# A change to a kernel

A Trainium2 kernel in Tile. Each change is traced through the code before it is run; then its result is given, and at the end why.

## The inputs

From the reference program:

~~~python
D_MODEL = 2048
BATCH = 1
SEQ = 256
DEPTH = 1
N_HEADS = 8
HEAD_DIM = 128
V_HEAD_DIM = 2 * HEAD_DIM
QK_WIDTH = N_HEADS * 2 * HEAD_DIM
ATTN_WIDTH = N_HEADS * V_HEAD_DIM
ROPE_THETA = 10000.0
Q_BLOCK = 128
SUBLN_EPS = 1e-5
LAMBDA_STD = 0.1
CONV_CH = D_MODEL
CONV_WIDTH = 31
LN_EPS = 1e-5
D_FF = 4 * D_MODEL
NORM_EPS = 1e-6
NEG_INF = -1e30
IN_WIDTH = 2 * QK_WIDTH + ATTN_WIDTH + 2 * CONV_CH + 2 * D_MODEL
SPLITS = (QK_WIDTH, 2 * QK_WIDTH, 2 * QK_WIDTH + ATTN_WIDTH,
          2 * QK_WIDTH + ATTN_WIDTH + 2 * CONV_CH,
          2 * QK_WIDTH + ATTN_WIDTH + 2 * CONV_CH + D_MODEL)
kernel_name = 'hybrid_diffattn_conformer_gated'
_first_inputs = setup_inputs
_narrow_inputs = setup_inputs
~~~

The reference program's inputs, by name, type and shape:

~~~text
x: float32 [1, 256, 2048]
pre_mix_gain: float32 [1, 2048]
w_in: float32 [1, 2048, 14336]
lambda_q1: float32 [1, 128]
lambda_k1: float32 [1, 128]
lambda_q2: float32 [1, 128]
lambda_k2: float32 [1, 128]
subln_gain: float32 [1, 256]
glu_bias: float32 [1, 4096]
dw_kernel: float32 [1, 31, 2048]
dw_bias: float32 [1, 2048]
conv_ln_gain: float32 [1, 2048]
conv_ln_bias: float32 [1, 2048]
w_conv_out: float32 [1, 2048, 2048]
b_conv_out: float32 [1, 2048]
w_out: float32 [1, 2048, 2048]
post_mix_gain: float32 [1, 2048]
pre_ff_gain: float32 [1, 2048]
w_ff1: float32 [1, 2048, 8192]
w_ff2: float32 [1, 8192, 2048]
post_ff_gain: float32 [1, 2048]
~~~

## The kernel

This version passes the check below.

~~~python
import math
from contextlib import ExitStack
import numpy as np
import concourse.bass as bass
import concourse.tile as tile
from concourse import mybir
from concourse.masks import make_identity
from concourse._compat import with_exitstack
F32 = mybir.dt.float32
F32R = mybir.dt.float32r
AF = mybir.ActivationFunctionType
ALU = mybir.AluOpType
AX = mybir.AxisListType
PSUM = bass.MemoryType.PSUM
P = 128
S = 256
NT = S // P
D = 2048
KT = D // P
NH = 8
HD = 128
VD = 256
CW = 31
DFF = 8192
CHUNK = 2048
NB = D // 512
SUBLN_EPS = 1e-5
LN_EPS = 1e-5
NORM_EPS = 1e-6
LAM_INIT = 0.8 - 0.6 * math.exp(0.0)
SCALE = HD ** -0.5
NEG_INF = -1e30
NQ = 4
WBUFS = 3
CONV_LATE = 4000
CHAIN = 400
CHAINS = 2
WARM = 27
AHEAD = 3
LAG = 4
V_PRE, V_GV, V_GG, V_DWB, V_LNG, V_LNB, V_FF, V_DW = 0, 1, 2, 3, 4, 5, 6, 7
NV = V_DW + CW
@with_exitstack
def tile_layer(ctx, tc, x, vecs, lams, rope_t, subln, b_conv, post_mix, post_ff,
               w_q, w_k, w_v, w_cv, w_cg, w_ga, w_gc, w_co, w_o, w_f1, w_f2, out):
    nc = tc.nc
    const = ctx.enter_context(tc.tile_pool(name="const", bufs=1))
    rawp = ctx.enter_context(tc.tile_pool(name="rawp", bufs=3))
    whp = ctx.enter_context(tc.tile_pool(name="whp", bufs=WBUFS))
    wlp = ctx.enter_context(tc.tile_pool(name="wlp", bufs=WBUFS))
    actp = ctx.enter_context(tc.tile_pool(name="actp", bufs=9))
    psm = ctx.enter_context(tc.tile_pool(name="psm", bufs=2, space=PSUM))
    psx = ctx.enter_context(tc.tile_pool(name="psx", bufs=1, space=PSUM))
    order = []
    for ct in range(KT):
        order += [w_cv[ct], w_cg[ct]]
    for g in range(NH // 2):
        for h in (2 * g, 2 * g + 1):
            order += [w_q[2 * h], w_q[2 * h + 1], w_k[2 * h], w_k[2 * h + 1]]
        order += [w_v[g, kc] for kc in range(4)]
    for w in (w_ga, w_gc, w_co, w_o):
        order += [w[n, kc] for n in range(NB) for kc in range(4)]
    order_len_before_ff = len(order)
    for q in range(NQ):
        order += [w_f1[q * KT + ct] for ct in range(KT)]
        order += [w_f2[n, q * 4 + kc] for n in range(NB) for kc in range(4)]
    n_mix = order_len_before_ff
    queue = []
    state = {"next": 0, "live": 0}
    def fill(pinned=False):
        while state["live"] < WBUFS and state["next"] < len(order):
            i = state["next"]
            raw = rawp.tile([P, CHUNK], F32, name="raw")
            wh = whp.tile([P, CHUNK], F32R, name="wh")
            wl = wlp.tile([P, CHUNK], F32R, name="wl")
            pieces = 4 if n_mix <= i < n_mix + 3 else 1
            w = CHUNK // pieces
            for j in range(pieces):
                sl = slice(j * w, (j + 1) * w)
                nc.sync.dma_start(raw[:, sl], order[i][:, sl])
                a = nc.scalar.copy(wh[:, sl], raw[:, sl])
                b = nc.vector.tensor_sub(wl[:, sl], raw[:, sl], wh[:, sl].bitcast(F32))
                if pinned:
                    tc.keep_in_program_order(a)
                    tc.keep_in_program_order(b)
            queue.append((wh, wl))
            state["next"] += 1
            state["live"] += 1
    def take():
        if not queue:
            fill()
        return queue.pop(0)
    def done(refill=True):
        state["live"] -= 1
        if refill:
            fill()
    class Act:
        def __init__(self, pool, name):
            self.tiles = [None] * (KT // 2)
            self.pool, self.name = pool, name
        def pair(self, j):
            if self.tiles[j] is None:
                self.tiles[j] = self.pool.tile([P, 2, 2 * S], F32R, name=self.name)
            return self.tiles[j]
        def hi(self, k, a=0, b=S):
            return self.pair(k // 2)[:, k % 2, a:b]
        def both(self, k):
            return self.pair(k // 2)[:, k % 2]
        def lo(self, k, a=0, b=S):
            return self.pair(k // 2)[:, k % 2, S + a:S + b]
        def put_pair(self, j, src):
            t = self.pair(j)
            nc.scalar.copy(t[:, :, 0:S], src)
            nc.vector.tensor_sub(t[:, :, S:], src, t[:, :, 0:S].bitcast(F32))
        def put(self, k, src):
            nc.scalar.copy(self.hi(k), src)
            nc.vector.tensor_sub(self.lo(k), src, self.hi(k).bitcast(F32))
        def put_gain(self, k, src, gain):
            a = nc.scalar.activation(self.hi(k), src, AF.Copy, scale=gain)
            b = nc.vector.scalar_tensor_tensor(self.lo(k), src, gain, self.hi(k).bitcast(F32),
                                               op0=ALU.mult, op1=ALU.subtract)
            return a, b
    def new_ps():
        return psm.tile([P, 2, 512], F32, name="ps")
    def ws_k(ps, wt, acts, k, pinned=False):
        wh, wl = wt
        sl = slice(k * P, (k + 1) * P)
        a = nc.tensor.matmul(ps, wh[:, sl], acts.both(k), start=(k == 0), stop=False)
        if pinned:
            tc.keep_in_program_order(a)
        b = nc.tensor.matmul(ps[:, S:], wl[:, sl], acts.hi(k), start=False, stop=(k == KT - 1))
        if pinned:
            tc.keep_in_program_order(b)
    def ws_pair(acts, together=False):
        ps = new_ps()
        if together:
            wts = [take(), take()]
            for k in range(KT // 2):
                for j in range(2):
                    ws_k(ps[:, j], wts[j], acts, k)
            for j in range(2):
                for k in range(KT // 2, KT):
                    ws_k(ps[:, j], wts[j], acts, k)
                done()
        else:
            for j in range(2):
                wt = take()
                for k in range(KT):
                    ws_k(ps[:, j], wt, acts, k)
                done()
        return ps
    def ws_sum(dst, ps):
        nc.scalar.copy(dst, ps[:, :, S:])
        nc.vector.tensor_tensor(dst, dst, ps[:, :, 0:S], op=ALU.add)
    def as_part(ps, wt, acts, kc, t):
        wh, wl = wt
        for kk in range(4):
            k = kc * 4 + kk
            sl = slice(kk * 512, (kk + 1) * 512)
            a, b = t * P, (t + 1) * P
            nc.tensor.matmul(ps, acts.hi(k, a, b), wh[:, sl], start=(k == 0), stop=False)
            nc.tensor.matmul(ps, acts.hi(k, a, b), wl[:, sl], start=False, stop=False)
            nc.tensor.matmul(ps, acts.lo(k, a, b), wh[:, sl], start=False, stop=(k == KT - 1))
    def as_block(acts, stagger=False, apart=False):
        ps = new_ps()
        pss = [ps[:, 0], aux_ps()] if apart else [ps[:, t] for t in range(NT)]
        for kc in range(2 if stagger else 4):
            wt = take()
            for t in range(NT):
                as_part(pss[t], wt, acts, kc, t)
            done(refill=not (apart and kc == 3))
        if stagger:
            wts = [take(), take()]
            for t in range(NT):
                for j in range(2):
                    as_part(pss[t], wts[j], acts, 2 + j, t)
            done()
            done()
        return pss
    def rsqrt(dst, src, eps_tile, scale=1.0):
        nc.scalar.activation(dst, src, AF.Sqrt, bias=eps_tile, scale=scale)
        nc.vector.reciprocal(dst, dst)
    XT = ["s0", "s1", "t", "o"]
    xi = [0]
    def aux_ps():
        tag = XT[xi[0] % 4]
        xi[0] += 1
        return psx.tile([P, 512], F32, name="aux", tag=tag)
    pin = tc.keep_in_program_order
    x_r = x.rearrange("(t p) d -> p t d", p=P)
    xst = ExitStack()
    xsp = xst.enter_context(tc.tile_pool(name="xsp", bufs=1))
    x_sb = xsp.tile([P, NT, D], F32, name="x_sb")
    for j in range(4):
        for t in range(NT):
            nc.sync.dma_start(x_sb[:, t, j * 512:(j + 1) * 512], x_r[:, t, j * 512:(j + 1) * 512])
    epsn = const.tile([P, 1], F32, name="epsn")
    nc.vector.memset(epsn, NORM_EPS)
    warm = const.tile([P, 1], F32, name="warm")
    nc.scalar.activation(warm, epsn, AF.Sqrt)
    ident = const.tile([P, P], F32, name="ident")
    make_identity(nc, ident)
    ones = const.tile([P, P], F32, name="ones")
    nc.vector.memset(ones, 1.0)
    epss = const.tile([P, 1], F32, name="epss")
    nc.vector.memset(epss, SUBLN_EPS)
    epsl = const.tile([P, 1], F32, name="epsl")
    nc.vector.memset(epsl, LN_EPS)
    mask = const.tile([P, S], F32, name="mask")
    nc.gpsimd.memset(mask, 0.0)
    nc.gpsimd.affine_select(mask[:, P:S], mask[:, P:S], pattern=[[-1, P]], compare_op=ALU.is_ge,
                            fill=NEG_INF, base=0, channel_multiplier=1)
    for i in range(WARM):
        pin(nc.tensor.matmul(aux_ps()[:, 0:P], ident, ident, start=True, stop=True))
    lead = [(rawp.tile([P, CHUNK], F32, name="raw"), whp.tile([P, CHUNK], F32R, name="wh"),
             wlp.tile([P, CHUNK], F32R, name="wl")) for i in range(3)]
    state["next"] = state["live"] = 3
    def lead_load(i, j):
        sl = slice(j * 512, (j + 1) * 512)
        pin(nc.sync.dma_start(lead[i][0][:, sl], order[i][:, sl]))
    def lead_hi(i, a, b):
        raw, wh, wl = lead[i]
        pin(nc.scalar.copy(wh[:, a:b], raw[:, a:b]))
    def lead_lo(i, a, b, eng):
        raw, wh, wl = lead[i]
        pin(eng.tensor_sub(wl[:, a:b], raw[:, a:b], wh[:, a:b].bitcast(F32)))
    lead_load(0, 0)
    vec = const.tile([P, KT, NV], F32, name="vec")
    pin(nc.sync.dma_start(vec, vecs))
    lead_load(1, 0)
    for j in range(1, 4):
        lead_load(0, j)
        lead_load(1, j)
    for j in range(4):
        lead_load(2, j)
    def vcol(ct, r):
        return vec[:, ct, r:r + 1]
    ss = const.tile([P, NT, 5], F32, name="ss")
    rr = const.tile([P, NT], F32, name="rr")
    xs = xsp.tile([P, NT, D], F32, name="xs")
    for j in range(4):
        for t in range(NT):
            a, b = j * 512, (j + 1) * 512
            if j == 3:
                b = a + 256
            if t == 0 or j == 3:
                sa = slice(b, b + 256) if j == 3 else slice(a, b)
                c = 4 if j == 3 else j
                pin(nc.scalar.activation(xs[:, t, sa], x_sb[:, t, sa], AF.Square, accum_out=ss[:, t, c:c + 1]))
            if t == 1 or j == 3:
                pin(nc.vector.tensor_tensor_reduce(xs[:, t, a:b], x_sb[:, t, a:b], x_sb[:, t, a:b], 1.0, 0.0,
                                                   op0=ALU.mult, op1=ALU.add, accum_out=ss[:, t, j:j + 1]))
    nc.vector.tensor_reduce(rr, ss, axis=AX.X, op=ALU.add)
    rsqrt(rr, rr, epsn, 1.0 / D)
    ua = Act(actp, "act")
    def scale_x(t, a, b):
        pin(nc.vector.tensor_scalar(xs[:, t, a:b], x_sb[:, t, a:b], rr[:, t:t + 1], None, op0=ALU.mult))
    turned = {}
    def turn(k):
        turned[k] = aux_ps()[:, 0:S]
        for t in range(NT):
            pin(nc.tensor.transpose(turned[k][:, t * P:(t + 1) * P], xs[:, t, k * P:(k + 1) * P], ident))
    lead_ps = new_ps()
    def lead_mm(i, k):
        ws_k(lead_ps[:, i], lead[i][1:], ua, k, pinned=True)
    for t in range(NT):
        scale_x(t, 0, P)
    lead_hi(0, 0, 512)
    lead_lo(0, 0, P, nc.vector)
    for t in range(NT):
        scale_x(t, P, 512)
    for k in range(AHEAD):
        turn(k)
    for k in range(KT):
        j, i = divmod(k, 4)
        for ins in ua.put_gain(k, turned[k], vcol(k, V_PRE)):
            pin(ins)
        if i == 0:
            lead_hi(1, j * 512, (j + 1) * 512)
            lead_lo(1, j * 512, (j + 1) * 512, nc.gpsimd)
        if k == 0:
            lead_lo(0, P, 512, nc.vector)
        if i < 2 and j < 3:
            scale_x(i, (j + 1) * 512, (j + 2) * 512)
        if i == 2 and j < 3:
            lead_hi(0, (j + 1) * 512, (j + 2) * 512)
        if i == 3 and j < 3:
            lead_lo(0, (j + 1) * 512, (j + 2) * 512, nc.vector)
        if j == 3:
            lead_hi(2, i * 512, (i + 1) * 512)
            lead_lo(2, i * 512, (i + 1) * 512, nc.gpsimd)
        lead_mm(0, k)
        if k + AHEAD < KT:
            turn(k + AHEAD)
        if k >= LAG:
            lead_mm(1, k - LAG)
    queue.append(lead[2][1:])
    done()
    for k in range(KT - LAG, KT):
        lead_mm(1, k)
    done()
    xst.close()
    rope_sb = const.tile([P, 2, S], F32, name="rope_sb")
    tc.keep_in_program_order(nc.sync.dma_start(rope_sb, rope_t))
    sub8 = const.tile([P, VD], F32, name="sub8")
    tc.keep_in_program_order(nc.sync.dma_start(sub8, subln.partition_broadcast(P)))
    lam_in = const.tile([P, 4, HD], F32, name="lam_in")
    tc.keep_in_program_order(nc.sync.dma_start(lam_in, lams.partition_broadcast(P)))
    mid = ExitStack()
    osb_p = mid.enter_context(tc.tile_pool(name="osb_p", bufs=1))
    o_sb = osb_p.tile([P, NT, D], F32, name="o_sb")
    oss = const.tile([P, NT, NH], F32, name="oss")
    cpool = mid.enter_context(tc.tile_pool(name="cpool", bufs=KT))
    lnp = mid.enter_context(tc.tile_pool(name="lnp", bufs=1))
    tmpp = mid.enter_context(tc.tile_pool(name="tmpp", bufs=2))
    y_all = lnp.tile([P, KT, S], F32, name="y_all")
    acc1 = lnp.tile([P, S], F32, name="acc1")
    acc2 = lnp.tile([P, S], F32, name="acc2")
    order_only = mybir.DependencyInfo(mybir.DependencyClass.NoSync, mybir.DependencyReason.DATA)
    tails = []
    def conv(ct, c):
        y = y_all[:, ct]
        with tc.high_priority(offset=-CONV_LATE):
            first = nc.vector.tensor_scalar(y, c[:, 0:S], vcol(ct, V_DW), vcol(ct, V_DWB), op0=ALU.mult, op1=ALU.add)
            if ct >= CHAINS:
                tc.add_manual_dep(first.ins, tails[ct - CHAINS].name, order_only, reason="few filters at a time")
            for j in range(1, CW):
                i = nc.vector.scalar_tensor_tensor(y, c[:, j:j + S], vcol(ct, V_DW + j), y, op0=ALU.mult, op1=ALU.add)
            tails.append(i.ins)
            if ct == 0:
                nc.vector.tensor_copy(acc1, y)
            else:
                nc.vector.tensor_tensor(acc1, acc1, y, op=ALU.add)
    for ct in range(KT):
        ps = ws_pair(ua) if ct else lead_ps
        z = tmpp.tile([P, 2, S], F32, name="z")
        ws_sum(z, ps)
        nc.scalar.activation(z[:, 1], z[:, 1], AF.Sigmoid, bias=vcol(ct, V_GG))
        c = cpool.tile([P, CW - 1 + S], F32, name="c")
        nc.gpsimd.memset(c[:, 0:CW - 1], 0.0)
        nc.vector.scalar_tensor_tensor(c[:, CW - 1:], z[:, 0], vcol(ct, V_GV), z[:, 1], op0=ALU.add, op1=ALU.mult)
        conv(ct, c)
    att = ExitStack()
    qkp = att.enter_context(tc.tile_pool(name="qkp", bufs=2))
    atp = att.enter_context(tc.tile_pool(name="atp", bufs=2))
    lam_s = const.tile([P, 4], F32, name="lam_s")
    lam_p = tmpp.tile([P, S], F32, name="sq").rearrange("p (a d) -> p a d", a=2)
    nc.vector.tensor_tensor(lam_p, lam_in[:, 0:4:2], lam_in[:, 1:4:2], op=ALU.mult)
    nc.vector.tensor_reduce(lam_s[:, 0:2], lam_p, axis=AX.X, op=ALU.add)
    tc.keep_in_program_order(nc.scalar.activation(lam_s[:, 0:2], lam_s[:, 0:2], AF.Exp))
    nc.vector.tensor_tensor(lam_s[:, 2:3], lam_s[:, 1:2], lam_s[:, 0:1], op=ALU.subtract)
    nlam = const.tile([P, 1], F32, name="nlam")
    nc.vector.tensor_scalar(nlam, lam_s[:, 2:3], -LAM_INIT, None, op0=ALU.add)
    nc.vector.tensor_scalar(sub8, sub8, 1.0 - LAM_INIT, None, op0=ALU.mult)
    def rope(dst):
        ps = ws_pair(ua)
        z = tmpp.tile([P, 2, S], F32, name="z")
        ws_sum(z, ps)
        sw = atp.tile([P, 2, S], F32, name="sw", bufs=1)
        nc.scalar.copy(sw[0:64], z[64:128])
        nc.scalar.copy(sw[64:128], z[0:64])
        nc.vector.tensor_tensor(z, z, rope_sb[:, 0:1].to_broadcast([P, 2, S]), op=ALU.mult)
        nc.vector.tensor_tensor(sw, sw, rope_sb[:, 1:2].to_broadcast([P, 2, S]), op=ALU.mult)
        nc.vector.tensor_tensor(dst, z, sw, op=ALU.add)
    def attend(h, qT, kT, v, vo):
        s0 = psx.tile([P, 512], F32, name="s0", tag="s0")
        s1 = psx.tile([P, 512], F32, name="s1", tag="s1")
        pr = atp.tile([P, 2, 3 * P], F32, name="pr")
        mx = atp.tile([P, 4], F32, name="mx")
        sm = atp.tile([P, 4], F32, name="sm")
        for m in range(2):
            a0 = s0[:, m * P:(m + 1) * P]
            a1 = s1[:, m * S:(m + 1) * S]
            nc.tensor.matmul(a0, qT[:, m, 0:P], kT[:, m, 0:P], start=True, stop=True)
            nc.tensor.matmul(a1, qT[:, m, P:S], kT[:, m, :], start=True, stop=True)
            nc.vector.tensor_tensor_reduce(pr[:, m, 0:P], a0, mask[:, P:S], 1.0, NEG_INF,
                                           op0=ALU.add, op1=ALU.max, accum_out=mx[:, 2 * m:2 * m + 1])
            nc.vector.tensor_tensor_reduce(pr[:, m, P:3 * P], a1, mask, 1.0, NEG_INF,
                                           op0=ALU.add, op1=ALU.max, accum_out=mx[:, 2 * m + 1:2 * m + 2])
        nc.vector.tensor_scalar(mx, mx, -SCALE, None, op0=ALU.mult)
        for m in range(2):
            for q, sl in ((0, slice(0, P)), (1, slice(P, 3 * P))):
                c = 2 * m + q
                nc.scalar.activation(pr[:, m, sl], pr[:, m, sl], AF.Exp, scale=SCALE, bias=mx[:, c:c + 1],
                                     accum_out=sm[:, c:c + 1])
        nc.vector.reciprocal(sm, sm)
        nc.vector.tensor_scalar(sm[:, 2:4], sm[:, 2:4], nlam, None, op0=ALU.mult)
        aa = atp.tile([P, 3 * P], F32, name="aa")
        for q, sl in ((0, slice(0, P)), (1, slice(P, 3 * P))):
            nc.scalar.activation(pr[:, 1, sl], pr[:, 1, sl], AF.Copy, scale=sm[:, 2 + q:3 + q])
            nc.vector.scalar_tensor_tensor(aa[:, sl], pr[:, 0, sl], sm[:, q:q + 1], pr[:, 1, sl],
                                           op0=ALU.mult, op1=ALU.add)
        pt = psx.tile([P, 512], F32, name="pt", tag="t")[:, 0:3 * P]
        for i in range(3):
            nc.tensor.transpose(pt[:, i * P:(i + 1) * P], aa[:, i * P:(i + 1) * P], ident)
        aT = atp.tile([P, 3 * P], F32, name="aT")
        nc.scalar.copy(aT, pt)
        po = psx.tile([P, 512], F32, name="po", tag="o").rearrange("p (t e) -> p t e", t=NT)
        nc.tensor.matmul(po[:, 0], aT[:, 0:P], v[:, 0, vo:vo + VD], start=True, stop=True)
        nc.tensor.matmul(po[:, 1], aT[:, P:2 * P], v[:, 0, vo:vo + VD], start=True, stop=False)
        nc.tensor.matmul(po[:, 1], aT[:, 2 * P:3 * P], v[:, 1, vo:vo + VD], start=False, stop=True)
        for t in range(NT):
            sq = tmpp.tile([P, VD], F32, name="sq")
            nc.scalar.activation(sq, po[:, t], AF.Square, scale=1.0 / math.sqrt(VD),
                                 accum_out=oss[:, t, h:h + 1])
        nc.vector.tensor_tensor(o_sb[:, :, h * VD:(h + 1) * VD], po,
                                sub8.unsqueeze(1).to_broadcast([P, NT, VD]), op=ALU.mult)
    for g in range(NH // 2):
        qk = []
        for h in (2 * g, 2 * g + 1):
            qT = qkp.tile([P, 2, S], F32, name="qT")
            kT = qkp.tile([P, 2, S], F32, name="kT")
            rope(qT)
            rope(kT)
            qk.append((qT, kT))
        ps = as_block(ua)
        v = qkp.tile([P, NT, 512], F32, name="v", bufs=1)
        for t in range(NT):
            nc.scalar.copy(v[:, t], ps[t])
        for i in range(2):
            attend(2 * g + i, qk[i][0], qk[i][1], v, i * VD)
    att.close()
    rsqrt(oss, oss, epss)
    gat = ExitStack()
    gp = gat.enter_context(tc.tile_pool(name="gp", bufs=3))
    gc = gat.enter_context(tc.tile_pool(name="gc", bufs=1))
    bco = gc.tile([P, D], F32, name="bco")
    nc.gpsimd.dma_start(bco, b_conv.partition_broadcast(P))
    for n in range(NB):
        ps = as_block(ua)
        for t in range(NT):
            sg = gp.tile([P, 512], F32, name="gt")
            nc.scalar.activation(sg, ps[t], AF.Sigmoid)
            for i in range(2):
                h = 2 * n + i
                dst = o_sb[:, t, h * VD:(h + 1) * VD]
                nc.vector.scalar_tensor_tensor(dst, dst, oss[:, t, h:h + 1], sg[:, i * VD:(i + 1) * VD],
                                               op0=ALU.mult, op1=ALU.mult)
    ca = Act(actp, "act")
    pm = aux_ps()[:, 0:S]
    nc.tensor.matmul(pm, ones, acc1, start=True, stop=True)
    nc.scalar.mul(acc1, pm, 1.0 / D)
    for j in range(4):
        yj = y_all[:, 4 * j:4 * j + 4]
        nc.vector.tensor_tensor(yj, yj, acc1.unsqueeze(1).to_broadcast([P, 4, S]), op=ALU.subtract)
        for ct in range(4 * j, 4 * j + 4):
            if ct == 0:
                nc.scalar.activation(acc2, y_all[:, ct], AF.Square)
            else:
                sq = tmpp.tile([P, S], F32, name="sq")
                nc.scalar.activation(sq, y_all[:, ct], AF.Square)
                nc.vector.tensor_tensor(acc2, acc2, sq, op=ALU.add)
    pv = aux_ps()[:, 0:S]
    nc.tensor.matmul(pv, ones, acc2, start=True, stop=True)
    rsqrt(acc2, pv, epsl, 1.0 / D)
    for j in range(8):
        yj = y_all[:, 2 * j:2 * j + 2]
        nc.vector.tensor_tensor(yj, yj, acc2.unsqueeze(1).to_broadcast([P, 2, S]), op=ALU.mult)
        sg = gp.tile([P, 512], F32, name="gt").rearrange("p (a t) -> p a t", a=2)
        for i in range(2):
            ct = 2 * j + i
            nc.scalar.activation(sg[:, i], y_all[:, ct], AF.Sigmoid, scale=vcol(ct, V_LNG), bias=vcol(ct, V_LNB))
            nc.vector.tensor_scalar(y_all[:, ct], y_all[:, ct], vcol(ct, V_LNG), vcol(ct, V_LNB),
                                    op0=ALU.mult, op1=ALU.add)
        nc.vector.tensor_tensor(yj, yj, sg, op=ALU.mult)
    sgc = gc.tile([P, NT, D], F32, name="sgc")
    for n in range(NB):
        ps = as_block(ua)
        for t in range(NT):
            nc.scalar.activation(sgc[:, t, n * 512:(n + 1) * 512], ps[t], AF.Sigmoid)
    for j in range(8):
        ca.put_pair(j, y_all[:, 2 * j:2 * j + 2])
    ma = Act(actp, "act")
    for n in range(NB):
        ps = as_block(ca)
        ns = slice(n * 512, (n + 1) * 512)
        for t in range(NT):
            tm = gp.tile([P, 512], F32, name="gt")
            nc.vector.tensor_tensor(tm, ps[t], bco[:, ns], op=ALU.add)
            nc.vector.tensor_tensor(tm, tm, sgc[:, t, ns], op=ALU.mult)
            nc.vector.tensor_tensor(o_sb[:, t, ns], o_sb[:, t, ns], tm, op=ALU.add)
        for j in (2 * n, 2 * n + 1):
            pt = aux_ps()
            for i in range(2):
                k = 2 * j + i
                for t in range(NT):
                    nc.tensor.transpose(pt[:, i * S + t * P:i * S + (t + 1) * P], o_sb[:, t, k * P:(k + 1) * P], ident)
            ma.put_pair(j, pt.rearrange("p (a t) -> p a t", a=2))
    gat.close()
    mid.close()
    fin = ctx.enter_context(tc.tile_pool(name="fin", bufs=1))
    fin2 = ctx.enter_context(tc.tile_pool(name="fin2", bufs=2))
    gpool = ctx.enter_context(tc.tile_pool(name="gpool", bufs=KT // 2))
    pmx = fin.tile([P, D], F32, name="pmx")
    nc.gpsimd.dma_start(pmx, post_mix.partition_broadcast(P))
    y_sb = fin.tile([P, NT, D], F32, name="y_sb")
    h_sb = fin.tile([P, NT, D], F32, name="h_sb")
    nc.gpsimd.dma_start(h_sb, x_r)
    yss = fin.tile([P, NT, NB], F32, name="yss")
    r1 = fin.tile([P, NT], F32, name="r1")
    ypre = fin.tile([P, NT], F32, name="ypre")
    hss = fin.tile([P, NT, NB], F32, name="hss")
    tc.keep_in_program_order(nc.scalar.activation(warm, epsn, AF.Sqrt))
    for n in range(NB):
        ps = as_block(ma, apart=(n == NB - 1))
        ns = slice(n * 512, (n + 1) * 512)
        with tc.high_priority(offset=CHAIN if n == NB - 1 else 0):
            for t in range(NT):
                sq = fin2.tile([P, 512], F32, name="fsq")
                nc.scalar.activation(sq, ps[t], AF.Square, accum_out=yss[:, t, n:n + 1])
                if n == NB - 1:
                    nc.scalar.activation(r1[:, t:t + 1], yss[:, t, n:n + 1], AF.Sqrt, bias=ypre[:, t:t + 1],
                                         scale=1.0 / D)
                if n < NB - 1 or t < NT - 1:
                    nc.vector.tensor_tensor(y_sb[:, t, ns], ps[t], pmx[:, ns], op=ALU.mult)
        if n == NB - 2:
            nc.vector.tensor_reduce(ypre, yss[:, :, 0:NB - 1], axis=AX.X, op=ALU.add)
            nc.vector.tensor_scalar(ypre, ypre, 1.0 / D, NORM_EPS, op0=ALU.mult, op1=ALU.add)
    def mix_out(n, t):
        ns = slice(n * 512, (n + 1) * 512)
        nc.vector.scalar_tensor_tensor(h_sb[:, t, ns], y_sb[:, t, ns], r1[:, t:t + 1], h_sb[:, t, ns],
                                       op0=ALU.mult, op1=ALU.add)
    u2 = Act(actp, "act")
    with tc.high_priority(offset=CHAIN):
        for t in range(NT):
            nc.vector.reciprocal(r1[:, t:t + 1], r1[:, t:t + 1])
            if t < NT - 1:
                for n in range(NB):
                    mix_out(n, t)
        for n in range(NB):
            if n == NB - 1:
                nc.vector.tensor_tensor(y_sb[:, NT - 1, ns], ps[NT - 1], pmx[:, ns], op=ALU.mult)
            mix_out(n, NT - 1)
            for k in range(4 * n, 4 * n + 4):
                pt = aux_ps()[:, 0:S]
                for t in range(NT):
                    nc.tensor.transpose(pt[:, t * P:(t + 1) * P], h_sb[:, t, k * P:(k + 1) * P], ident)
                u2.put_gain(k, pt, vcol(k, V_FF))
            if n == 1:
                fill(pinned=True)
    r2 = fin.tile([P, NT], F32, name="r2")
    r2b = fin.tile([P, S], F32, name="r2b")
    dg = fin.tile([P, NT, P], F32, name="dg")
    def second_norm():
        for t in range(NT):
            for n in range(NB):
                sq = fin2.tile([P, 512], F32, name="fsq")
                i = nc.scalar.activation(sq, h_sb[:, t, n * 512:(n + 1) * 512], AF.Square, accum_out=hss[:, t, n:n + 1])
                if t == 0 and n == 0:
                    tc.keep_in_program_order(i)
        nc.vector.tensor_reduce(r2, hss, axis=AX.X, op=ALU.add)
        rsqrt(r2, r2, epsn, 1.0 / D)
        pr2 = aux_ps()[:, 0:S]
        for t in range(NT):
            nc.vector.tensor_scalar(dg[:, t], ident, r2[:, t:t + 1], None, op0=ALU.mult)
            nc.tensor.matmul(pr2[:, t * P:(t + 1) * P], ones, dg[:, t], start=True, stop=True)
        nc.scalar.copy(r2b, pr2)
    pff = pmx
    nc.gpsimd.dma_start(pff, post_ff.partition_broadcast(P))
    acc = y_sb
    fss = fin.tile([P, NT, NB], F32, name="fss")
    fpre = fin.tile([P, NT], F32, name="fpre")
    r3 = fin.tile([P, NT], F32, name="r3")
    for q in range(NQ):
        ga = Act(gpool, "g")
        for j in range(KT // 2):
            ps = ws_pair(u2, together=(q == 0 and j == 0))
            if q == 0 and j == 0:
                second_norm()
            z = fin2.tile([P, 2, S], F32, name="z")
            ws_sum(z, ps)
            nc.vector.tensor_tensor(z, z, r2b.unsqueeze(1).to_broadcast([P, 2, S]), op=ALU.mult)
            gg = fin2.tile([P, 2, S], F32, name="gg")
            nc.vector.scalar_tensor_tensor(gg, z, 0.0, z, op0=ALU.max, op1=ALU.mult)
            ga.put_pair(j, gg)
        for n in range(NB):
            ps = as_block(ga, stagger=(q == NQ - 1 and n == NB - 1), apart=(q == NQ - 1 and n == NB - 1))
            ns = slice(n * 512, (n + 1) * 512)
            for t in range(NT):
                dst = acc[:, t, ns]
                if q == 0:
                    nc.scalar.copy(dst, ps[t])
                else:
                    nc.vector.tensor_tensor(dst, ps[t], dst, op=ALU.add)
                if q == NQ - 1:
                    last = n == NB - 1
                    with tc.high_priority(offset=CHAIN if last else 0):
                        sq = fin2.tile([P, 512], F32, name="fsq")
                        nc.scalar.activation(sq, dst, AF.Square, accum_out=fss[:, t, n:n + 1])
                        if last:
                            nc.scalar.activation(r3[:, t:t + 1], fss[:, t, n:n + 1], AF.Sqrt, bias=fpre[:, t:t + 1],
                                                 scale=1.0 / D)
                        nc.vector.tensor_tensor(dst, dst, pff[:, ns], op=ALU.mult)
                        if last:
                            nc.vector.reciprocal(r3[:, t:t + 1], r3[:, t:t + 1])
            if q == NQ - 1 and n == NB - 2:
                nc.vector.tensor_reduce(fpre, fss[:, :, 0:NB - 1], axis=AX.X, op=ALU.add)
                nc.vector.tensor_scalar(fpre, fpre, 1.0 / D, NORM_EPS, op0=ALU.mult, op1=ALU.add)
    out_r = out.rearrange("(t p) d -> p t d", p=P)
    for t in range(NT):
        for n in range(NB):
            ns = slice(n * 512, (n + 1) * 512)
            nc.vector.scalar_tensor_tensor(acc[:, t, ns], acc[:, t, ns], r3[:, t:t + 1], h_sb[:, t, ns],
                                           op0=ALU.mult, op1=ALU.add)
            nc.sync.dma_start(out_r[:, t, ns], acc[:, t, ns])
def _rope_tables():
    d = np.arange(0, HD, 2, dtype=np.float32)
    inv = (np.float32(1.0) / (np.float32(10000.0) ** (d / np.float32(HD)))).astype(np.float32)
    ang = (np.arange(S, dtype=np.float32)[None, :] * inv[:, None]).astype(np.float32)
    c, s = np.cos(ang), np.sin(ang)
    return np.stack([np.concatenate([c, c]), np.concatenate([-s, s])], axis=1).astype(np.float32)
def _by_column(w):
    n = w.shape[1] // P
    return np.ascontiguousarray(w.reshape(KT, P, n, P).transpose(2, 1, 0, 3).reshape(n, P, CHUNK))
def _by_block(w):
    kc, nb = w.shape[0] // 512, w.shape[1] // 512
    return np.ascontiguousarray(w.reshape(kc, 4, P, nb, 512).transpose(3, 0, 2, 1, 4).reshape(nb, kc, P, CHUNK))
def kernel(**inputs):
    import concourse.bacc as _bacc
    from concourse.bass_utils import run_bass_kernel_spmd as _run
    i = {k: np.asarray(v) for k, v in inputs.items()}
    vecs = np.concatenate([
        i["pre_mix_gain"], i["glu_bias"].reshape(2, D), i["dw_bias"], i["conv_ln_gain"], i["conv_ln_bias"],
        i["pre_ff_gain"], i["dw_kernel"][0]], axis=0)
    w_in = i["w_in"][0]
    seg = [w_in[:, j * D:(j + 1) * D] for j in range(7)]
    arrays = {
        "x": i["x"][0],
        "vecs": np.ascontiguousarray(vecs.reshape(NV, KT, P).transpose(2, 1, 0)),
        "lams": np.concatenate([i["lambda_q1"], i["lambda_k1"], i["lambda_q2"], i["lambda_k2"]], axis=0),
        "rope": _rope_tables(),
        "subln": i["subln_gain"][0],
        "b_conv": i["b_conv_out"][0],
        "post_mix": i["post_mix_gain"][0],
        "post_ff": i["post_ff_gain"][0],
        "w_q": _by_column(seg[0]),
        "w_k": _by_column(seg[1]),
        "w_v": _by_block(seg[2]),
        "w_cv": _by_column(seg[3]),
        "w_cg": _by_column(seg[4]),
        "w_ga": _by_block(seg[5]),
        "w_gc": _by_block(seg[6]),
        "w_co": _by_block(i["w_conv_out"][0]),
        "w_o": _by_block(i["w_out"][0]),
        "w_f1": _by_column(i["w_ff1"][0]),
        "w_f2": _by_block(i["w_ff2"][0]),
    }
    nc = _bacc.Bacc("TRN2", target_bir_lowering=False, num_devices=1)
    feed, args = {}, []
    for name, a in arrays.items():
        a = np.ascontiguousarray(a)
        feed[f"in_{name}_dram"] = a
        args.append(nc.dram_tensor(f"in_{name}_dram", a.shape, mybir.dt.from_np(a.dtype), kind="ExternalInput").ap())
    args.append(nc.dram_tensor("out_0_dram", (S, D), F32, kind="ExternalOutput").ap())
    with tile.TileContext(nc, schedule_with_timeline_sim=True) as tc:
        tile_layer(tc, *args)
    r = _run(nc, [feed], core_ids=[0])
    return np.asarray(r.results[0]["out_0_dram"]).reshape(1, S, D)
~~~

## The check

Each version is built for the chip and then run in the instruction-level simulator with its race detector on. The run must end, and the outputs must be finite and agree with the reference within bounds. A version can fail by a data race, a semaphore race, a deadlock, NaN or inf, wrong values, a read of memory that it has not written, or a refusal by the build. The simulator fills memory that was never written with NaN and refuses most reads of bytes that still belong to an earlier tile. Tile gives a tile its slot at its first write; tiles of one tag take their slots in the order in which the code first writes them, while other ready work may be reordered; a deadlock over slots is found when the kernel is built.

## Change 1, to the kernel above

~~~diff
--- before.py
+++ after.py
@@ -38,6 +38,7 @@
 WARM = 27
 AHEAD = 3
 LAG = 4
+EARLY = 3
 V_PRE, V_GV, V_GG, V_DWB, V_LNG, V_LNB, V_FF, V_DW = 0, 1, 2, 3, 4, 5, 6, 7
 NV = V_DW + CW
 @with_exitstack
@@ -67,25 +68,41 @@
     n_mix = order_len_before_ff
     queue = []
     state = {"next": 0, "live": 0}
-    def fill(pinned=False):
+    pin = tc.keep_in_program_order
+    def load(pieces):
+        i = state["next"]
+        state["next"] += 1
+        state["live"] += 1
+        chunk = (rawp.tile([P, CHUNK], F32, name="raw"), whp.tile([P, CHUNK], F32R, name="wh"),
+                 wlp.tile([P, CHUNK], F32R, name="wl"))
+        for j in range(pieces):
+            load_part(chunk, i, j, pieces)
+        queue.append(chunk[1:])
+        return chunk
+    def load_part(chunk, i, j, pieces, pinned=False):
+        w = CHUNK // pieces
+        sl = slice(j * w, (j + 1) * w)
+        a = nc.sync.dma_start(chunk[0][:, sl], order[i][:, sl])
+        if pinned:
+            pin(a)
+    def split_hi(chunk, a, b, pinned=False):
+        raw, wh, wl = chunk
+        i = nc.scalar.copy(wh[:, a:b], raw[:, a:b])
+        if pinned:
+            pin(i)
+    def split_lo(chunk, a, b, eng=None, pinned=False):
+        raw, wh, wl = chunk
+        i = (eng or nc.vector).tensor_sub(wl[:, a:b], raw[:, a:b], wh[:, a:b].bitcast(F32))
+        if pinned:
+            pin(i)
+    def fill():
         while state["live"] < WBUFS and state["next"] < len(order):
-            i = state["next"]
-            raw = rawp.tile([P, CHUNK], F32, name="raw")
-            wh = whp.tile([P, CHUNK], F32R, name="wh")
-            wl = wlp.tile([P, CHUNK], F32R, name="wl")
-            pieces = 4 if n_mix <= i < n_mix + 3 else 1
+            pieces = 4 if n_mix <= state["next"] < n_mix + 2 else 1
+            chunk = load(pieces)
             w = CHUNK // pieces
             for j in range(pieces):
-                sl = slice(j * w, (j + 1) * w)
-                nc.sync.dma_start(raw[:, sl], order[i][:, sl])
-                a = nc.scalar.copy(wh[:, sl], raw[:, sl])
-                b = nc.vector.tensor_sub(wl[:, sl], raw[:, sl], wh[:, sl].bitcast(F32))
-                if pinned:
-                    tc.keep_in_program_order(a)
-                    tc.keep_in_program_order(b)
-            queue.append((wh, wl))
-            state["next"] += 1
-            state["live"] += 1
+                split_hi(chunk, j * w, (j + 1) * w)
+                split_lo(chunk, j * w, (j + 1) * w)
     def take():
         if not queue:
             fill()
@@ -131,23 +148,13 @@
         b = nc.tensor.matmul(ps[:, S:], wl[:, sl], acts.hi(k), start=False, stop=(k == KT - 1))
         if pinned:
             tc.keep_in_program_order(b)
-    def ws_pair(acts, together=False):
+    def ws_pair(acts):
         ps = new_ps()
-        if together:
-            wts = [take(), take()]
-            for k in range(KT // 2):
-                for j in range(2):
-                    ws_k(ps[:, j], wts[j], acts, k)
-            for j in range(2):
-                for k in range(KT // 2, KT):
-                    ws_k(ps[:, j], wts[j], acts, k)
-                done()
-        else:
-            for j in range(2):
-                wt = take()
-                for k in range(KT):
-                    ws_k(ps[:, j], wt, acts, k)
-                done()
+        for j in range(2):
+            wt = take()
+            for k in range(KT):
+                ws_k(ps[:, j], wt, acts, k)
+            done()
         return ps
     def ws_sum(dst, ps):
         nc.scalar.copy(dst, ps[:, :, S:])
@@ -186,7 +193,29 @@
         tag = XT[xi[0] % 4]
         xi[0] += 1
         return psx.tile([P, 512], F32, name="aux", tag=tag)
-    pin = tc.keep_in_program_order
+    def stream(acts, src, gain, wts, hook, ident):
+        ps = new_ps()
+        turned = {}
+        def turn(k):
+            turned[k] = aux_ps()[:, 0:S]
+            for t in range(NT):
+                pin(nc.tensor.transpose(turned[k][:, t * P:(t + 1) * P], src[:, t, k * P:(k + 1) * P], ident))
+        for k in range(AHEAD):
+            turn(k)
+        for k in range(KT):
+            for i in acts.put_gain(k, turned.pop(k), vcol(k, gain)):
+                pin(i)
+            hook(*divmod(k, 4))
+            ws_k(ps[:, 0], wts[0], acts, k, pinned=True)
+            if k + AHEAD < KT:
+                turn(k + AHEAD)
+            if k >= LAG:
+                ws_k(ps[:, 1], wts[1], acts, k - LAG, pinned=True)
+        done()
+        for k in range(KT - LAG, KT):
+            ws_k(ps[:, 1], wts[1], acts, k, pinned=True)
+        done()
+        return ps
     x_r = x.rearrange("(t p) d -> p t d", p=P)
     xst = ExitStack()
     xsp = xst.enter_context(tc.tile_pool(name="xsp", bufs=1))
@@ -212,27 +241,16 @@
                             fill=NEG_INF, base=0, channel_multiplier=1)
     for i in range(WARM):
         pin(nc.tensor.matmul(aux_ps()[:, 0:P], ident, ident, start=True, stop=True))
-    lead = [(rawp.tile([P, CHUNK], F32, name="raw"), whp.tile([P, CHUNK], F32R, name="wh"),
-             wlp.tile([P, CHUNK], F32R, name="wl")) for i in range(3)]
-    state["next"] = state["live"] = 3
-    def lead_load(i, j):
-        sl = slice(j * 512, (j + 1) * 512)
-        pin(nc.sync.dma_start(lead[i][0][:, sl], order[i][:, sl]))
-    def lead_hi(i, a, b):
-        raw, wh, wl = lead[i]
-        pin(nc.scalar.copy(wh[:, a:b], raw[:, a:b]))
-    def lead_lo(i, a, b, eng):
-        raw, wh, wl = lead[i]
-        pin(eng.tensor_sub(wl[:, a:b], raw[:, a:b], wh[:, a:b].bitcast(F32)))
-    lead_load(0, 0)
+    lead = [load(0) for i in range(3)]
+    load_part(lead[0], 0, 0, 4, pinned=True)
     vec = const.tile([P, KT, NV], F32, name="vec")
     pin(nc.sync.dma_start(vec, vecs))
-    lead_load(1, 0)
+    load_part(lead[1], 1, 0, 4, pinned=True)
     for j in range(1, 4):
-        lead_load(0, j)
-        lead_load(1, j)
+        for i in range(2):
+            load_part(lead[i], i, j, 4, pinned=True)
     for j in range(4):
-        lead_load(2, j)
+        load_part(lead[2], 2, j, 4, pinned=True)
     def vcol(ct, r):
         return vec[:, ct, r:r + 1]
     ss = const.tile([P, NT, 5], F32, name="ss")
@@ -255,50 +273,31 @@
     ua = Act(actp, "act")
     def scale_x(t, a, b):
         pin(nc.vector.tensor_scalar(xs[:, t, a:b], x_sb[:, t, a:b], rr[:, t:t + 1], None, op0=ALU.mult))
-    turned = {}
-    def turn(k):
-        turned[k] = aux_ps()[:, 0:S]
-        for t in range(NT):
-            pin(nc.tensor.transpose(turned[k][:, t * P:(t + 1) * P], xs[:, t, k * P:(k + 1) * P], ident))
-    lead_ps = new_ps()
-    def lead_mm(i, k):
-        ws_k(lead_ps[:, i], lead[i][1:], ua, k, pinned=True)
+    def first_hook(j, i):
+        here = (j * 512, (j + 1) * 512)
+        ahead = ((j + 1) * 512, (j + 2) * 512)
+        if i == 0:
+            split_hi(lead[1], *here, pinned=True)
+            split_lo(lead[1], *here, eng=nc.gpsimd, pinned=True)
+        if j == 0 and i == 0:
+            split_lo(lead[0], P, 512, pinned=True)
+        if j < 3:
+            if i < 2:
+                scale_x(i, *ahead)
+            elif i == 2:
+                split_hi(lead[0], *ahead, pinned=True)
+            else:
+                split_lo(lead[0], *ahead, pinned=True)
+        else:
+            split_hi(lead[2], i * 512, (i + 1) * 512, pinned=True)
+            split_lo(lead[2], i * 512, (i + 1) * 512, eng=nc.gpsimd, pinned=True)
     for t in range(NT):
         scale_x(t, 0, P)
-    lead_hi(0, 0, 512)
-    lead_lo(0, 0, P, nc.vector)
+    split_hi(lead[0], 0, 512, pinned=True)
+    split_lo(lead[0], 0, P, pinned=True)
     for t in range(NT):
         scale_x(t, P, 512)
-    for k in range(AHEAD):
-        turn(k)
-    for k in range(KT):
-        j, i = divmod(k, 4)
-        for ins in ua.put_gain(k, turned[k], vcol(k, V_PRE)):
-            pin(ins)
-        if i == 0:
-            lead_hi(1, j * 512, (j + 1) * 512)
-            lead_lo(1, j * 512, (j + 1) * 512, nc.gpsimd)
-        if k == 0:
-            lead_lo(0, P, 512, nc.vector)
-        if i < 2 and j < 3:
-            scale_x(i, (j + 1) * 512, (j + 2) * 512)
-        if i == 2 and j < 3:
-            lead_hi(0, (j + 1) * 512, (j + 2) * 512)
-        if i == 3 and j < 3:
-            lead_lo(0, (j + 1) * 512, (j + 2) * 512, nc.vector)
-        if j == 3:
-            lead_hi(2, i * 512, (i + 1) * 512)
-            lead_lo(2, i * 512, (i + 1) * 512, nc.gpsimd)
-        lead_mm(0, k)
-        if k + AHEAD < KT:
-            turn(k + AHEAD)
-        if k >= LAG:
-            lead_mm(1, k - LAG)
-    queue.append(lead[2][1:])
-    done()
-    for k in range(KT - LAG, KT):
-        lead_mm(1, k)
-    done()
+    lead_ps = stream(ua, xs, V_PRE, [take(), take()], first_hook, ident)
     xst.close()
     rope_sb = const.tile([P, 2, S], F32, name="rope_sb")
     tc.keep_in_program_order(nc.sync.dma_start(rope_sb, rope_t))
@@ -516,45 +515,46 @@
         if n == NB - 2:
             nc.vector.tensor_reduce(ypre, yss[:, :, 0:NB - 1], axis=AX.X, op=ALU.add)
             nc.vector.tensor_scalar(ypre, ypre, 1.0 / D, NORM_EPS, op0=ALU.mult, op1=ALU.add)
-    def mix_out(n, t):
-        ns = slice(n * 512, (n + 1) * 512)
-        nc.vector.scalar_tensor_tensor(h_sb[:, t, ns], y_sb[:, t, ns], r1[:, t:t + 1], h_sb[:, t, ns],
-                                       op0=ALU.mult, op1=ALU.add)
+    def mix_out(t, a, b):
+        pin(nc.vector.scalar_tensor_tensor(h_sb[:, t, a:b], y_sb[:, t, a:b], r1[:, t:t + 1], h_sb[:, t, a:b],
+                                           op0=ALU.mult, op1=ALU.add))
+    def square(t, n):
+        sq = fin2.tile([P, 512], F32, name="fsq")
+        pin(nc.scalar.activation(sq, h_sb[:, t, n * 512:(n + 1) * 512], AF.Square, accum_out=hss[:, t, n:n + 1]))
+    def second_hook(j, i):
+        a, b = (j + 1) * 512, (j + 2) * 512
+        if i == 0 and j == 1:
+            pin(nc.vector.tensor_tensor(y_sb[:, NT - 1, ns], ps[NT - 1], pmx[:, ns], op=ALU.mult))
+        if i == 0 and j == EARLY - 1:
+            mix_out(0, EARLY * 512, D)
+        if i == 1 and j < 3:
+            mix_out(1, a, b)
+        if i == 2:
+            split_hi(third, j * 512, (j + 1) * 512, pinned=True)
+            split_lo(third, j * 512, (j + 1) * 512, pinned=True)
+        if i == 3:
+            for t in range(NT):
+                square(t, j)
     u2 = Act(actp, "act")
     with tc.high_priority(offset=CHAIN):
-        for t in range(NT):
-            nc.vector.reciprocal(r1[:, t:t + 1], r1[:, t:t + 1])
-            if t < NT - 1:
-                for n in range(NB):
-                    mix_out(n, t)
-        for n in range(NB):
-            if n == NB - 1:
-                nc.vector.tensor_tensor(y_sb[:, NT - 1, ns], ps[NT - 1], pmx[:, ns], op=ALU.mult)
-            mix_out(n, NT - 1)
-            for k in range(4 * n, 4 * n + 4):
-                pt = aux_ps()[:, 0:S]
-                for t in range(NT):
-                    nc.tensor.transpose(pt[:, t * P:(t + 1) * P], h_sb[:, t, k * P:(k + 1) * P], ident)
-                u2.put_gain(k, pt, vcol(k, V_FF))
-            if n == 1:
-                fill(pinned=True)
+        third = load(4)
+        pin(nc.vector.reciprocal(r1[:, 0:1], r1[:, 0:1]))
+        for n in range(EARLY):
+            mix_out(0, n * 512, (n + 1) * 512)
+        pin(nc.vector.reciprocal(r1[:, 1:2], r1[:, 1:2]))
+        mix_out(1, 0, P)
+        mix_out(1, P, 512)
+        lead_ps = stream(u2, h_sb, V_FF, [take(), take()], second_hook, ident)
     r2 = fin.tile([P, NT], F32, name="r2")
     r2b = fin.tile([P, S], F32, name="r2b")
     dg = fin.tile([P, NT, P], F32, name="dg")
-    def second_norm():
-        for t in range(NT):
-            for n in range(NB):
-                sq = fin2.tile([P, 512], F32, name="fsq")
-                i = nc.scalar.activation(sq, h_sb[:, t, n * 512:(n + 1) * 512], AF.Square, accum_out=hss[:, t, n:n + 1])
-                if t == 0 and n == 0:
-                    tc.keep_in_program_order(i)
-        nc.vector.tensor_reduce(r2, hss, axis=AX.X, op=ALU.add)
-        rsqrt(r2, r2, epsn, 1.0 / D)
-        pr2 = aux_ps()[:, 0:S]
-        for t in range(NT):
-            nc.vector.tensor_scalar(dg[:, t], ident, r2[:, t:t + 1], None, op0=ALU.mult)
-            nc.tensor.matmul(pr2[:, t * P:(t + 1) * P], ones, dg[:, t], start=True, stop=True)
-        nc.scalar.copy(r2b, pr2)
+    nc.vector.tensor_reduce(r2, hss, axis=AX.X, op=ALU.add)
+    rsqrt(r2, r2, epsn, 1.0 / D)
+    pr2 = aux_ps()[:, 0:S]
+    for t in range(NT):
+        nc.vector.tensor_scalar(dg[:, t], ident, r2[:, t:t + 1], None, op0=ALU.mult)
+        nc.tensor.matmul(pr2[:, t * P:(t + 1) * P], ones, dg[:, t], start=True, stop=True)
+    nc.scalar.copy(r2b, pr2)
     pff = pmx
     nc.gpsimd.dma_start(pff, post_ff.partition_broadcast(P))
     acc = y_sb
@@ -564,9 +564,7 @@
     for q in range(NQ):
         ga = Act(gpool, "g")
         for j in range(KT // 2):
-            ps = ws_pair(u2, together=(q == 0 and j == 0))
-            if q == 0 and j == 0:
-                second_norm()
+            ps = ws_pair(u2) if q or j else lead_ps
             z = fin2.tile([P, 2, S], F32, name="z")
             ws_sum(z, ps)
             nc.vector.tensor_tensor(z, z, r2b.unsqueeze(1).to_broadcast([P, 2, S]), op=ALU.mult)
~~~

### Trace

1. Hunks in order.
 a. `EARLY = 3` is added.
 b. `fill` is split into `load`, `load_part`, `split_hi` and `split_lo` (tags raw, wh, wl, three slots each). The four-piece range shrinks to `n_mix + 2`, and `pin` moves up.
 c. `ws_pair` loses `together`.
 d. `stream` is new: one `ps` from psm, `aux_ps()` tiles from psx (tags s0, s1, t, o, one slot each), pinned transposes, `put_gain` and matmuls.
 e. The lead loads use `load(0)` and `load_part`.
 f. The first norm's loop becomes `first_hook` plus `stream`.
 g. The second norm's loop becomes `second_hook` plus `stream`. It touches h_sb, y_sb, r1, hss, fsq, u2, `third` and the closure names `ps` and `ns`.
 h. `second_norm` is inlined, and the first FF pair uses `lead_ps`.

2. Loads at the head. `load(0)` runs three times: `range(0)` issues no DMA, next = live = 3, and the queue holds three (wh, wl) pairs. The twelve quarter loads then cover each raw tile completely (4 x 512 = 2048). `[take(), take()]` leaves lead[2] queued, and the first `done()` drops live to 2 and fills index 3. Before, `queue.append(lead[2][1:])` stood just ahead of the same `done()`, so the queue order is unchanged.

3. First stream, by hand.
 - At k=0, `put_gain(0)` is followed by hi and lo of lead[1] columns 0:512, lo of lead[0] columns 128:512, and `scale_x(0, 512, 1024)`. Then come matmul 0 and `turn(3)`, which reads columns 384:512, scaled before the stream.
 - At k=1, `scale_x(1, 512, 1024)` precedes `turn(4)`, columns 512:640.
 - At k=5, the 1024:1536 scaling ends before `turn(8)`.
 - At k=15, lead[2]'s last quarter is split and no turn remains.
 
 The order equals the removed loop line for line. `vcol` is defined later in the text but before the call, so its closure resolves. Does any aux slot wait on a late reader here? Each turned tile is read only by its own `put_gain`. `turn(k+3)` takes a tag last used by tile k-1, or by a warmup matmul output at the very start. Tile k-1's readers come earlier in program order. This closes.

4. Queue at the second stream. In the last w_o block, live is 3 at kc=0. The dones for kc 0 to 2 fill n_mix-1, n_mix and n_mix+1, and kc=3 uses `refill=not (apart and kc == 3)`, which is False. So live = 2 and the queue holds f1[0] and f1[1]. `third = load(4)` takes n_mix+2 and live becomes 3. The takes return f1[0] and f1[1]. The wh and wl slots of `third` come from chunk n_mix-1, whose readers are the w_o matmuls. Its splits at i=2 for j=0..3 cover all four quarters. The count agrees.

5. Column readiness in the second stream.
 - h_sb for t=0: columns 0:1536 are mixed before the stream and 1536:2048 at k=8, ahead of `turn(12)` at k=9.
 - h_sb for t=1: columns 0:512 are mixed before, 512:1024 at k=1 ahead of `turn(4)`, 1024:1536 at k=5 ahead of `turn(8)`, and 1536:2048 at k=9 ahead of `turn(12)`.
 - y_sb for t=1, last block: written at k=4 by the multiply in `second_hook`, ahead of its reader at k=9.
 - `square(t, j)` at i=3 reads mixed columns, and all eight hss entries are written before the reduce.
 
 `ns` is still slice(1536, 2048) and `ps` is still the list from `as_block`, because `stream` binds its own local `ps`. Values are right if the instructions can run in this order.

6. Which buffer is `ps[NT - 1]`? In `as_block` with `apart=True`, `pss = [ps[:, 0], aux_ps()]`. So `ps[1]` is an aux tile, in the one-slot tag with index X mod 4. Its readers are the Square in the block loop and the y_sb multiply. The block loop skips the multiply for this tile through `if n < NB - 1 or t < NT - 1:`. Its only multiply is now `pin(nc.vector.tensor_tensor(y_sb[:, NT - 1, ns], ps[NT - 1], ...))` at j=1, i=0, that is k=4.

7. What do the turns take meanwhile? No `aux_ps()` call lies between that block and the stream.
 - `turn(0)`, `turn(1)` and `turn(2)` take X+1, X+2 and X+3.
 - `turn(3)`, at the end of k=0, takes X+4, which is the same tag as X.
 
 With `bufs=1`, the first write of turned[3] needs the apart tile released, and a release depends on all accessors. The multiply of k=4 is one of them.

8. Can the multiply run first? The pinned VectorE order is: lo of `put_gain(0)`, lo of `put_gain(1)`, `mix_out(1, 512, 1024)`, lo of `put_gain(2)`, `split_lo(third, ...)`, lo of `put_gain(3)`, lo of `put_gain(4)`, then the multiply in `hook(1, 0)`. Lo of `put_gain(3)` reads turned[3], which the pinned transposes of `turn(3)` write. The chain is:
 - the transposes of `turn(3)` wait for the release of the apart tile;
 - the release waits for the multiply;
 - the multiply is held behind lo of `put_gain(3)` by the pins;
 - lo of `put_gain(3)` waits for the transposes of `turn(3)`.
 
 This is a closed cycle.

9. Did the passing code have the same shape? There too the multiply stood at n == NB-1, after twelve turns in text, so turn 3 reused tag X before it. But the multiply, the transposes and the `put_gain` instructions were all unpinned. The multiply depends only on PSUM and pmx, both ready, so the scheduler could issue it early and release the slot. The pins remove that freedom. `tc.high_priority` surrounds the whole region and does not change the pinned order.

10. Could another slot or engine break the cycle? psx has one slot per tag and X+4 cannot choose another tag. PE is also pinned: `turn(3)` must precede ws_k of k=1 and all later matmuls of the stream, so the stream stops there on PE. ScalarE stops at hi of `put_gain(3)`. Nothing outside the cycle performs the multiply.

11. Remaining places. u2 takes the ninth act slot and then slots of `ma`, freed by the finished w_o matmuls. psm has two slots, one for the apart block's `ps` and one for `lead_ps`. The fsq tag rotates over two slots on ScalarE. `pr2` comes after the turns. PSUM groups: `start` at k == 0 covers the whole 512-column bank of `ps[:, 0]` or `ps[:, 1]`, and the two halves are different banks. No fault here.

12. Weighing. Data order, queue and columns close. The one fault is certain on any schedule that respects the pins: `turn(3)` needs the bank that the k=4 multiply must first release, and that multiply is pinned behind the consumer of `turn(3)`. The forecast is a deadlock over the aux slot, found when the kernel is built. The residual doubt is the exact strength of `keep_in_program_order`, whose definition is not printed.

Verdict before the run: it deadlocks (chance of passing: 6 in 100).

### Result

The version deadlocked.

~~~text
DeadlockException: Deadlock detected!
Tile raw_6980 (needed by I-6983, InstDMACopy from kernel.py::85) is waiting for a slot of tag 'raw' (without tag= or offset=, a tile's tag is its name) of pool 'rawp' (bufs=3); all of that tag's slots are held by raw_6714, raw_6902, raw_6916.
Tile aux_6743 (needed by I-6744, InstMatmult from kernel.py::202) is waiting for a slot of tag 's1' of pool 'psx' (bufs=1); all of that tag's slots are held by aux_6574.
Tile wh_6903 (needed by I-6906, InstTensorCopy from kernel.py::90) is waiting for a slot of tag 'wh' (without tag= or offset=, a tile's tag is its name) of pool 'whp' (bufs=3); all of that tag's slots are held by wh_6630, wh_6669, wh_6715.
If the tiles on a line above must be live at the same time, raise bufs= for their tag or give some of them another tag.
  line 653, in kernel: with tile.TileContext(nc, schedule_with_timeline_sim=True) as tc:
~~~

## Trying a fix

Step 8 found this fault. aux_6743, first written by I-6744, is turned[3]; aux_6574 is the apart tile. After 27 + 16 + 2 + 8 = 53 earlier `aux_ps()` calls, both take 's1'. The raw and wh lines follow downstream. The multiply must precede `turn(3)`.

~~~diff
--- before.py
+++ after.py
@@ -524,5 +524,5 @@
     def second_hook(j, i):
         a, b = (j + 1) * 512, (j + 2) * 512
-        if i == 0 and j == 1:
+        if i == 0 and j == 0:
             pin(nc.vector.tensor_tensor(y_sb[:, NT - 1, ns], ps[NT - 1], pmx[:, ns], op=ALU.mult))
         if i == 0 and j == EARLY - 1:
~~~

At k=0 the hook issues the multiply before `turn(3)` and behind only `put_gain(0)` on VectorE. Its operands need nothing from the stream, so the 's1' slot is released and its reader at k=9 still finds the y_sb columns written. No tile or slot is added. The raw and wh waits should clear once the matmuls reach k=15. The remaining risk is a second slot cycle among the pinned splits of `third` or the squares, hidden by the first; the counted order shows none. Chance of passing: 88 in 100.

The patched version passed the check.

The run confirms that the k=0 multiply removes the cycle and that no second one was hidden; the patched version was not run on a chip. The patch cures the fault for the check and gives up the k=4 place, so the multiply now precedes lo of `put_gain(1)`. Just before `stream` would also do. "behind only `put_gain(0)`" omits the pinned reciprocals and `mix_out` calls. "53 earlier" fits aux_6574; turned[3] follows 57.

## Why change 1 failed

The rule that decides the case is that a tile's slot in a tag with `bufs=1` passes on only after its last reader, so that reader must not be pinned behind a reader of the next tile in the tag. It comes from `bufs=1`, `XT[xi[0] % 4]`, the pins and the message. Before the change the multiply, the transposes and the gains were unpinned, so the multiply could be ordered first.

On a chip. The build stops while the instructions are being ordered, so no program exists and nothing reaches a chip.

The trace in hindsight. Steps 6 to 8 decided it, and they hold. Recounting the ids gives wh_6630, wh_6669 and wh_6715 as f1[0], f1[1] and `third`, which agrees with step 4. The result bears on the doubt in step 12 about the strength of `keep_in_program_order`, whose definition is not printed: the pins did hold the multiply back. The patched version moves that one pinned multiply and passes, which also bears out the orders counted in steps 5 and 11. Step 9's account of why the earlier order worked fits the printed pins.

To carry over. When a rewrite pins instructions that were free to move, check each tile of a one-slot tag for a reader pinned after the consumer of the next tile in that tag. Count the rotating tags from the tile's allocation, including any tile taken earlier outside the loop.
